# A change to a kernel

A Trainium2 kernel in raw Bass. Each change is traced through the code before it is run; then its result is given, and at the end why.

## The inputs

From the reference program:

~~~python
D_MODEL = 1024
BATCH = 1
SEQ = 256
DEPTH = 1
DEC_BATCH = 8
DEC_SEQ = 4
PAST_LEN = 2048
PAGE_SIZE = 128
HEAD_DIM = 64
N_ATT_HEADS = 12
ATT_WIDTH = N_ATT_HEADS * HEAD_DIM
CONV_GROUPS = 4
CONV_WIDTH = D_MODEL - ATT_WIDTH
CONV_K = 3
DILATION_PATTERNS = ((128, 1), (512, 4), (2048, 16))
WINDOW_MAX = max(w for w, _ in DILATION_PATTERNS)
Q_BLOCK = 128
ROPE_THETA = 10000.0
N_EXPERTS = 32
TOP_K = 4
D_FF = D_MODEL
SWIGLU_ALPHA = 1.702
SWIGLU_LIMIT = 7.0
MOE_BLOCK = 128
NORM_EPS = 1e-6
NEG_INF = -1e30
IN_PROJ_WIDTH = 3 * ATT_WIDTH + 3 * CONV_WIDTH
IN_SPLITS = (ATT_WIDTH, 2 * ATT_WIDTH, 3 * ATT_WIDTH,
             3 * ATT_WIDTH + CONV_WIDTH, 3 * ATT_WIDTH + 2 * CONV_WIDTH)
kernel_name = 'hybrid_dilated_attn_shortconv_moe_step'
_drawn_inputs = setup_inputs
def setup_inputs(seed: int = 0) -> dict:
    key = jax.random.key(seed)
    ks = jax.random.split(key, 32)
    f32 = jnp.float32
    wbuf = min(WINDOW_MAX, PAST_LEN)
    def nrm(k, shape, scale=1.0):
        return jax.random.normal(k, shape, f32) * scale
    L = DEPTH
    return {
        'x_prompt': nrm(ks[0], (BATCH, SEQ, D_MODEL)),
        'x_sample': nrm(ks[1], (DEC_BATCH, DEC_SEQ, D_MODEL)),
        'cache_k': nrm(ks[2], (L, DEC_BATCH, wbuf, N_ATT_HEADS, HEAD_DIM)),
        'cache_v': nrm(ks[3], (L, DEC_BATCH, wbuf, N_ATT_HEADS, HEAD_DIM)),
        'state_conv': nrm(ks[4], (L, DEC_BATCH, CONV_K - 1, CONV_WIDTH)),
        'c_prompt': nrm(ks[5], (BATCH, D_MODEL)),
        'c_sample': nrm(ks[6], (DEC_BATCH, D_MODEL)),
        'w_ada': nrm(ks[7], (L, D_MODEL, 6 * D_MODEL), D_MODEL ** -0.5),
        'b_ada': nrm(ks[8], (L, 6 * D_MODEL), 0.02),
        'g_norm_mix': 1.0 + nrm(ks[9], (L, D_MODEL), 0.02),
        'w_in': nrm(ks[10], (L, D_MODEL, IN_PROJ_WIDTH), D_MODEL ** -0.5),
        'conv_w': nrm(ks[11], (L, CONV_K, CONV_WIDTH), CONV_K ** -0.5),
        'g_attn_out': 1.0 + nrm(ks[12], (L, ATT_WIDTH), 0.02),
        'g_conv_out': 1.0 + nrm(ks[13], (L, CONV_WIDTH), 0.02),
        'w_out': nrm(ks[14], (L, D_MODEL, D_MODEL), D_MODEL ** -0.5),
        'g_norm_ffn': 1.0 + nrm(ks[15], (L, D_MODEL), 0.02),
        'w_router': nrm(ks[16], (L, D_MODEL, N_EXPERTS), D_MODEL ** -0.5),
        'b_router': nrm(ks[17], (L, N_EXPERTS), 0.01),
        'w_gate': nrm(ks[18], (L, N_EXPERTS, D_MODEL, D_FF), D_MODEL ** -0.5),
        'b_gate': nrm(ks[19], (L, N_EXPERTS, D_FF), 0.01),
        'w_up': nrm(ks[20], (L, N_EXPERTS, D_MODEL, D_FF), D_MODEL ** -0.5),
        'b_up': nrm(ks[21], (L, N_EXPERTS, D_FF), 0.01),
        'w_down': nrm(ks[22], (L, N_EXPERTS, D_FF, D_MODEL), D_FF ** -0.5),
        'b_down': nrm(ks[23], (L, N_EXPERTS, D_MODEL), 0.01),
        'g_final': 1.0 + nrm(ks[24], (D_MODEL,), 0.02),
    }
def setup_inputs(seed=0):
    import zlib
    import numpy as np
    out = dict(_drawn_inputs(seed))
    spreads = {}
    factors = {'g_conv_out': 3.043,
     'b_router': 4.713,
     'b_gate': 21.771,
     'b_up': 27.427,
     'b_down': 25.168,
     'g_final': 8.153,
     'g_attn_out': 3.022}
    for name, (base, spread) in spreads.items():
        noise = np.random.default_rng([zlib.crc32(name.encode()), seed]).standard_normal(out[name].shape)
        drawn = base * np.exp(spread * noise) if base else spread * noise
        out[name] = __import__('jax').numpy.asarray(drawn.astype(out[name].dtype))
    for name, factor in factors.items():
        out[name] = (out[name] * factor).astype(out[name].dtype)
    return out
~~~

## The kernel

This version passes the check below. Parts that the changes do not touch are left out, as marked.

~~~python
import math
from contextlib import ExitStack
import concourse.bass as bass
from concourse import mybir
F32 = mybir.dt.float32
I32 = mybir.dt.int32
U32 = mybir.dt.uint32
ALU = mybir.AluOpType
ACT = mybir.ActivationFunctionType
AX = mybir.AxisListType
ds = bass.ds
P = 128
D = 1024
KD = D // P
SEQ = 256
NSEQ = 8
TS = 4
NSAMP = NSEQ * TS
NT = SEQ + NSAMP
HEADS = 12
HD = 64
PAIRS = HEADS // 2
ATT = HEADS * HD
CONV = D - ATT
KA, KC = ATT // P, CONV // P
NIN = 3 * ATT + 3 * CONV
# ... lines 27 to 30 left out
NEG = -1e30
LIMIT = 7.0
ALPHA = 1.702
SCALE = HD ** -0.5
RECENT = 4
# ... lines 36 to 43 stand in the diff
IN_PIECES = NIN // 256
OUT_PIECES = D // 256
FRONT_PIECES = ADA_PIECES + IN_PIECES + OUT_PIECES
EXP_PIECES = 12
EARLY = 8
# ... lines 49 to 55 left out
def program(nc, x_prompt, x_sample, cache_k, cache_v, state_conv, c_prompt, c_sample,
# ... lines 57 to 61 left out
    with ctx:
        def sb(name, shape, dt=F32):
            return ctx.enter_context(nc.sbuf_tensor(name, shape, dt))
        def sem(name):
            return ctx.enter_context(nc.semaphore(name))
        ring = sb("ring", [P, SLOTS, PIECE])
        xT = sb("xT", [P, KD, NT])
        hT = sb("hT", [P, KD, NT])
        NA = (2 * CHUNKS * ATT) + 3 * 3 * ATT + KD * NT
        arena = sb("arena", [P, NA])
        def view(off, *shape):
            n = math.prod(shape)
            a = arena[:, off:off + n]
            if len(shape) == 2:
                a = a.rearrange("p (a b) -> p a b", b=shape[1])
            if len(shape) == 3:
                a = a.rearrange("p (a b c) -> p a b c", b=shape[1], c=shape[2])
            return a
        o_k, o_v = 0, CHUNKS * ATT
        o_z = 2 * CHUNKS * ATT
        o_s = o_z + 9 * ATT
        K = view(o_k, CHUNKS, ATT)
        V = view(o_v, CHUNKS, ATT)
        Z = view(o_z, 3, 3 * ATT)
        scratch = view(o_s, KD, NT)
        xtok = view(o_z, 3, D)
        crow = view(o_z + 3 * D, D)
        csig = view(o_v, D)
        vrows = view(o_z + 4 * D, P)
        srows = view(o_z + 4 * D + P, CONV)
        rstd = view(o_k, NT)
        rstd_c = view(o_k + NT, NT)
        rope1 = view(o_v, ATT)
        rope2 = view(o_v + ATT, ATT)
        BCU = view(o_s, 3 * KC, NT)
        CES = view(o_s + 3 * KC * NT, KC, NSEQ * 6)
        NCS = 2 + 2 * NSEQ
        CO = view(o_s + 3 * KC * NT + KC * NSEQ * 6, KC, NCS)
        COT = view(o_s + 3 * KC * NT + KC * NSEQ * 6 + KC * NCS, CONV)
# ... lines 101 to 108 stand in the diff
        ye = view(o, 3, D)
        brow = [view(o + D * b, D) for b in range(3)]
        o += 3 * D
        gate_rows, up_rows = view(o, D), view(o + D, D)
        o_y = o; o += 2 * D
# ... lines 114 to 143 left out
        xe = view(o_s, KD * NT)
        actT = hT[:, :, :].rearrange("p k n -> p (k n)")
        ytok = view(0, 3, D)
        ident = sb("ident", [P, P])
        ones = sb("ones", [P, P])
        vec = sb("vec", [P, 86])
        mods = sb("mods", [P, 48, 9])
        gs1 = sb("gs1", [P, KD, 9])
        gs2 = sb("gs2", [P, KD, 9])
# ... lines 153 to 163 stand in the diff
        ps = ctx.enter_context(nc.psum_tensor("ps", [P, 8, 512], F32))
        g_mix, g_ffn, g_fin = vec[:, 48:56], vec[:, 56:64], vec[:, 64:72]
        g_cat = vec[:, 72:80]
        taps = vec[:, 80:86]
        piece_in = [sem(f"piece_in{s}") for s in range(SLOTS)]
        pieces_used = sem("pieces_used")
        pe_passed = sem("pe_passed")
        in_rows = sem("in_rows")
        in_x = sem("in_x")
        in_tab = sem("in_tab")
        in_moe = sem("in_moe")
        k_in = [sem(f"k_in{c}") for c in range(CHUNKS)]
        v_in = sem("v_in")
        k_used = sem("k_used")
        v_used = sem("v_used")
        out_kv = sem("out_kv")
        out_end = sem("out_end")
        dve_step = sem("dve_step")
        (vec_T, vec_copied, x_T, x_copied, silu, c_T, c_copied, c_sig,
         ones_set, x_sq, cat_sq, x1_sq, x2_sq, x_ss, att_ss, conv_ss,
         x1_ss, x2_ss, x_std, att_std, conv_std, x1_std, x2_std, h_ready,
         rope_done, qk_samp_T, q_blocks_set, qk_T, qk_copied, conv_rows_T, conv_rows, conv_last,
# ... lines 186 to 189 left out
         bcu_made, bcu_copied, k_stored, conv_stored) = (sem(n) for n in (
            "vec_T", "vec_copied", "x_T", "x_copied", "silu", "c_T", "c_copied", "c_sig",
            "ones_set", "x_sq", "cat_sq", "x1_sq", "x2_sq", "x_ss", "att_ss", "conv_ss",
            "x1_ss", "x2_ss", "x_std", "att_std", "conv_std", "x1_std", "x2_std", "h_ready",
            "rope_done", "qk_samp_T", "q_blocks_set", "qk_T", "qk_copied", "conv_rows_T", "conv_rows", "conv_last",
            "conv_done", "p_scores_made", "p_masked", "p_max", "p_exped", "p_normed", "p_T", "p_T_copied",
            "p_out_made", "p_out_copied", "cat_ready", "x1_ready", "mix_made", "bias_T", "bias_copied", "h2_ready",
            "logits_made", "h2_T", "h2_copied", "selected", "places_made", "gates_T", "acc0_made", "counts_ready",
# ... lines 198 to 208 stand in the diff
        hot_T_made, hot_T_ready = sem("hot_T_made"), sem("hot_T_ready")
        gate_made, up_made, gate_copied, up_copied, gate_T, up_T = (sem(n) for n in (
            "gate_made", "up_made", "gate_copied", "up_copied", "gate_T", "up_T"))
        g_biased, g_clipped, g_sig, u_biased, u_clipped, glu, act_ready = (sem(n) for n in (
            "g_biased", "g_clipped", "g_sig", "u_biased", "u_clipped", "glu", "act_ready"))
        down_made, ye_ready = sem("down_made"), sem("ye_ready")
        comb_made, acc_ready = sem("comb_made"), sem("acc_ready")
        moe_zeros = sem("moe_zeros")
        counts = {}
        def step(ins, signal, by=1):
            ins.then_inc(signal, by)
            counts[signal.name] = counts.get(signal.name, 0) + by
            return counts[signal.name]
# ... lines 222 to 246 left out
        def bank_pair(b, w):
            return ps[:, b:b + 2, :].rearrange("p b c -> p (b c)")[:, 0:w]
        @block.sync
        def _(sp):
# ... lines 251 to 259 left out
            sp.dma_start(srows[0:2 * NSEQ, :], state_conv.rearrange("l b j c -> (l b j) c")).then_inc(in_rows, 16)
            sp.dma_start(ident[:, :], c_ident).then_inc(in_rows, 16)
            sp.dma_start(xtok[:, 0:2, :], x_prompt.rearrange("b (t p) d -> p (b t) d", p=P)).then_inc(in_x, 16)
            sp.dma_start(xtok[0:NSAMP, 2, :], x_sample.rearrange("b t d -> (b t) d")).then_inc(in_x, 16)
            for dst, src in ((rope[:, :, :, :], c_rope), (lcp[:, :], c_lcp), (lcs[:, :], c_lcs), (lcn[:, :, :], c_lcn)):
                sp.dma_start(dst, src).then_inc(in_tab, 16)
# ... lines 266 to 271 left out
            def load_k(s):
                for c in range(CHUNKS):
                    if (not isinstance(s, int) or s > 0) and c < RECENT:
                        sp.wait_ge(k_used, (s - 1) * CHUNKS + (c + 1 if c < RECENT - 1 else CHUNKS))
                    sp.dma_start(K[:, c, :], key_rows(cache_k, s, c)).then_inc(k_in[c], 16)
            def load_v(s):
                if not isinstance(s, int) or s > 0:
                    sp.wait_ge(v_used, s)
                for c in range(CHUNKS):
                    sp.dma_start(V[:, c, :], key_rows(cache_v, s, c)).then_inc(v_in, 16)
# ... lines 282 to 300 left out
            def expert_piece(e, j):
# ... lines 302 to 306 left out
                src = (w_gate, w_up, w_down)[j // 4][0, ds(e, 1), r:r + 256, :]
# ... lines 308 to 311 left out
            with sp.Fori(1, NSEQ) as s:
# ... lines 313 to 316 left out
            with sp.Fori(1, NEXP) as e:
# ... lines 318 to 320 left out
        def _(pool):
            pool.wait_ge(rope_done, 6)
            pool.wait_ge(z_copied, 27)
            zk, zv = Z[:, :, ATT:2 * ATT], Z[:, :, 2 * ATT:3 * ATT]
            pool.dma_start(k_prompt.rearrange("l b (t p) h e -> p (l b t) (h e)", p=P), zk[:, 0:2, :]).then_inc(k_stored, 16)
            pool.dma_start(k_sample.rearrange("l b t h e -> (l b t) (h e)"), zk[0:NSAMP, 2, :]).then_inc(k_stored, 16)
            pool.dma_start(v_prompt.rearrange("l b (t p) h e -> p (l b t) (h e)", p=P), zv[:, 0:2, :]).then_inc(out_kv, 16)
            pool.dma_start(v_sample.rearrange("l b t h e -> (l b t) (h e)"), zv[0:NSAMP, 2, :]).then_inc(out_kv, 16)
            pool.wait_ge(conv_rows, 1)
            pool.dma_start(conv_prompt.rearrange("l b j c -> (l b j) c"), COT[0:2, :]).then_inc(conv_stored, 16)
            pool.dma_start(conv_sample.rearrange("l b j c -> (l b j) c"), COT[2:NCS, :]).then_inc(conv_stored, 16)
# ... lines 332 to 338 stand in the diff
                             (brrow[0:1, :], b_router), (iota, c_iota), (tri, c_tri)):
                pool.dma_start(dst, src).then_inc(in_moe, 16)
            for t, (t0, tn) in enumerate(TOK_TILES):
                pool.wait_ge(y_copied, 2 * (t) + 2)
                dst = y_prompt[0, t0:t0 + P, :] if t < 2 else y_sample.rearrange("b t d -> (b t) d")
                pool.dma_start(dst, ytok[0:tn, t, :]).then_inc(out_end, 16)
            pool.wait_ge(out_end, 16 * 3)
        @block.tensor
        def _(te):
            tr = te.transpose
            def take_wait():
                te.sem_inc(pe_passed, 1)
            def mm(out, a, b, first, last):
                return te.matmul(out, a, b, start=first, stop=last)
            te.wait_ge(in_rows, 16 * 11)
            te.wait_ge(in_x, 32)
            tr(ps[:, 0, 0:86], vrows[0:86, :], ident[0:86, 0:86])
            for c in range(KC):
                last = tr(ps[:, 0, 96 + 16 * c:112 + 16 * c], srows[0:16, c * P:(c + 1) * P], ident[0:16, 0:16])
            step(last, vec_T)
# ... lines 359 to 416 left out
            for hp in range(PAIRS):
                b = 7 if hp % 2 == 0 else 0
                if hp == 1:
                    te.wait_ge(q_blocks_set, 1)
                if hp >= 2:
                    te.wait_ge(qk_copied, hp - 2 + 1)
                for i in range(4):
                    src = Z[:, i % 2, (i // 2) * ATT + hp * P:(i // 2) * ATT + (hp + 1) * P]
# ... lines 425 to 427 left out
            te.wait_ge(qk_copied, PAIRS - 1 + 1)
# ... lines 429 to 431 left out
            def p_scores(h):
                hp, a = h // 2, HD * (h % 2)
# ... lines 434 to 443 left out
            for h in range(HEADS):
                if h + 1 < HEADS:
                    p_scores(h + 1)
                hp, a = h // 2, HD * (h % 2)
# ... lines 448 to 450 left out
                for i in range(3):
                    last = tr(ps[:, 3 + h % 2, i * P:(i + 1) * P], pP[h % 2][:, i * P:(i + 1) * P], ident[:, :])
                step(last, p_T)
# ... lines 454 to 456 left out
                ob = 5 + h % 2
                v0 = 2 * ATT + h * HD
                mm(ps[a:a + HD, ob, 0:P], Z[:, 0, v0:v0 + HD], pPT[h % 2][:, 0:P], True, True)
                for i in range(2):
                    last = mm(ps[a:a + HD, ob, P:2 * P], Z[:, i, v0:v0 + HD],
# ... lines 462 to 537 stand in the diff
            te.wait_ge(cat_ready, KD)
            for c in range(KD):
                n = ADA_PIECES + IN_PIECES + c // 2
                arrived(te, n)
                w = slot_w(n)
# ... lines 543 to 545 left out
                for k in range(KD):
                    last = mm(ps[:, b, 0:NT], w[:, k, (c % 2) * P:(c % 2 + 1) * P], hT[:, k, :], k == 0, k == KD - 1)
                last.then_inc(pieces_used if c % 2 else mix_made, 1)
            te.wait_ge(in_moe, 16 * 7)
            for j in range(2):
                for k in range(KD):
                    last = tr(ps[:, 0, j * 256 + k * 32:j * 256 + (k + 1) * 32], brow[j][0:NEXP, k * P:(k + 1) * P],
                              ident[0:NEXP, 0:NEXP])
            step(last, bias_T)
# ... lines 555 to 605 left out
            def tokens_by_weights(e, x, pieces, b, m, wait_pieces, made, by, wait_x=None):
                w = KD * m
                for k in range(KD):
# ... lines 609 to 614 left out
                    for half in range(parts(m)):
                        wc = min(w, 512)
                        for q in range(P // m):
                            c0 = q * w + half * 512
# ... lines 619 to 679 left out
            def expert(e, first, last):
                n = count(e)
                by_width(te, n, lambda N: gate_up(e, N))
                if not last:
                    n1 = count(e + 1)
                    if not first:
                        te.wait_ge(hot_T_ready, UNITS * e)
                        take_wait()
                    by_width(te, n1, lambda N: gather(e + 1, N))
                by_width(te, n, lambda N: rows_T(e, N, len(slot_tiles(N)) - 1))
                if not last:
                    te.wait_ge(xe_ready, KD * e + 2 * KD)
                    take_wait()
                if not first:
# ... lines 694 to 696 left out
                    take_wait()
                by_width(te, n, lambda N: (hot_T(e, N), down(e, N)))
            expert(0, True, False)
            with te.Fori(1, NEXP - 1) as e:
# ... lines 701 to 706 left out
            for t, (t0, tn) in enumerate(TOK_TILES):
                for j in range(2):
                    for k in range(4):
                        last = tr(ps[0:tn, 1 + 2 * t + j, k * P:(k + 1) * P], hT[:, 4 * j + k, t0:t0 + tn], ident[:, :])
                    step(last, y_T)
        @block.vector
        def _(ve):
            def go(ins, signal=dve_step):
                ve.wait_ge(signal, step(ins, signal))
            def TT(out, a, b, op):
# ... lines 717 to 723 stand in the diff
            go(ve.tensor_copy(cst[:, :], ps[:, 0, 96:128]), vec_copied)
            ve.wait_ge(c_sig, 1)
            go(TT(crow[0:9, :], crow[0:9, :], csig[0:9, :], ALU.mult), silu)
            ve.wait_ge(c_T, 1)
            go(ve.tensor_copy(cT[:, :, :], ps[:, 1, 0:128].rearrange("p (k c) -> p k c", c=16)[:, :, 0:9]), c_copied)
            def recip(r, std):
                ve.wait_ge(std, 1)
                go(ve.reciprocal(r, r))
# ... lines 732 to 735 left out
            go(TT(hT[:, :, :], xT[:, :, :], bc_k(rstd), ALU.mult))
# ... lines 737 to 739 left out
            for gs, g, f in ((gs1, g_mix, 8), (gs2, g_ffn, 32)):
                go(ve.scalar_tensor_tensor(gs[:, :, :], mods[:, f:f + 8, :], 1.0,
                                           g.unsqueeze(2).to_broadcast([P, KD, 9]), ALU.add, ALU.mult))
            def samp(t):
                return t[:, :, SEQ:NT].rearrange("p k (s t) -> p k s t", t=TS)
            def per_seq(m):
                return m.unsqueeze(3).to_broadcast([P, KD, NSEQ, TS])
            def modulate(gs, f, name):
                for k in range(KD):
                    go(ve.tensor_scalar(hT[:, k, 0:SEQ], hT[:, k, 0:SEQ], gs[:, k, 0:1], mods[:, f + k, 0:1],
                                        ALU.mult, ALU.add))
                go(TT(samp(hT), samp(hT), per_seq(gs[:, :, 1:9]), ALU.mult))
                go(TT(samp(hT), samp(hT), per_seq(mods[:, f:f + 8, 1:9]), ALU.add), name)
            modulate(gs1, 0, h_ready)
            ve.wait_ge(in_tab, 16 * 4)
            for part in range(2):
                ve.wait_ge(z_copied, 3 * (3 * part + 2) + 3)
                for t, (t0, tn) in enumerate(TOK_TILES):
                    x = Z[0:tn, t, part * ATT:(part + 1) * ATT].rearrange("p (h e) -> p h e", e=HD)
                    r1 = rope1[0:tn, :].rearrange("p (h e) -> p h e", e=HD)
                    r2 = rope2[0:tn, :].rearrange("p (h e) -> p h e", e=HD)
                    H = HD // 2
                    def table(i, e0, n):
                        return rope[0:tn, t, i, e0:e0 + n].unsqueeze(1).to_broadcast([tn, HEADS, n])
                    go(TT(r1, x, table(0, 0, HD), ALU.mult))
                    go(TT(r2[:, :, 0:H], x[:, :, H:HD], table(1, 0, H), ALU.mult))
# ... lines 766 to 774 stand in the diff
            go(TT(ces[:, :, :, 2:6], samp(BCU[:, 2:4, :]), samp(BCU[:, 4:6, :]), ALU.mult))
            go(TT(BCU[:, 4:6, 0:SEQ], BCU[:, 2:4, 0:SEQ], BCU[:, 4:6, 0:SEQ], ALU.mult))
            go(ve.tensor_copy(CO[:, :, 0:2], BCU[:, 4:6, SEQ - 2:SEQ]))
            go(ve.tensor_copy(CO[:, :, 2:NCS].rearrange("p c (s j) -> p c s j", j=2), ces[:, :, :, 4:6]), conv_last)
            for c in range(KC):
                w = [taps[:, KC * j + c:KC * j + c + 1] for j in range(3)]
                y, cu = hT[:, KA + c, 0:SEQ], BCU[:, 4 + c, 0:SEQ]
                go(ve.tensor_scalar(y, cu, w[2], None, ALU.mult))
                for j in (1, 0):
                    d = 2 - j
                    go(ve.scalar_tensor_tensor(y[:, d:SEQ], cu[:, 0:SEQ - d], w[j], y[:, d:SEQ], ALU.mult, ALU.add))
                y = hT[:, KA + c, SEQ:NT].rearrange("p (s t) -> p s t", t=TS)
                go(ve.tensor_scalar(y, ces[:, c, :, 2:6], w[2], None, ALU.mult))
                for j in (1, 0):
                    go(ve.scalar_tensor_tensor(y, ces[:, c, :, j:j + 4], w[j], y, ALU.mult, ALU.add))
            go(TT(hT[:, KA:KD, :], hT[:, KA:KD, :], BCU[:, 0:2, :], ALU.mult), conv_done)
            blocks = ((0, 128), (128, 256))
            def p_mask(h):
# ... lines 793 to 796 left out
                go(ve.scalar_tensor_tensor(b, ps[:, 1 + h % 2, 0:384], SCALE, lcp[:, :], ALU.mult, ALU.add), p_masked)
                for i, (c0, cn) in enumerate(blocks):
                    go(ve.tensor_reduce(stat[:, 4 * (h % 2) + i:4 * (h % 2) + i + 1], b[:, c0:c0 + cn], AX.X, ALU.max,
                                        negate=True), p_max)
            def p_norm(h):
                b, s = pP[h % 2], stat[:, 4 * (h % 2) + 2:4 * (h % 2) + 4]
                ve.wait_ge(p_exped, 2 * (h) + 2)
                go(ve.reciprocal(s, s))
                for i, (c0, cn) in enumerate(blocks):
                    go(ve.tensor_scalar(b[:, c0:c0 + cn], b[:, c0:c0 + cn], s[:, i:i + 1], None, ALU.mult), p_normed)
            p_mask(0)
            for h in range(HEADS):
                if h + 1 < HEADS:
# ... lines 810 to 854 stand in the diff
            recip(rstd_c, conv_std)
            for k in range(KD):
                go(ve.scalar_tensor_tensor(hT[:, k, :], hT[:, k, :], g_cat[:, k:k + 1],
                                           rstd if k < KA else rstd_c, ALU.mult, ALU.mult), cat_ready)
            def residual(k, src, f, name):
                go(ve.scalar_tensor_tensor(xT[:, k, 0:SEQ], src[:, 0:SEQ], mods[:, f + k, 0:1], xT[:, k, 0:SEQ],
                                           ALU.mult, ALU.add))
                t = tmp32
                go(TT(t.rearrange("p (s t) -> p s t", t=TS), src[:, SEQ:NT].rearrange("p (s t) -> p s t", t=TS),
                      mods[:, f + k, 1:9].unsqueeze(2).to_broadcast([P, NSEQ, TS]), ALU.mult))
                go(TT(xT[:, k, SEQ:NT], xT[:, k, SEQ:NT], t, ALU.add), name)
            tmp32 = gs1[:, 0:4, :].rearrange("p a b -> p (a b)")[:, 0:NSAMP]
# ... lines 867 to 916 left out
            def one_hot_gated(e, N):
                for i, (s0, m) in enumerate(slot_tiles(N)):
# ... lines 919 to 927 left out
                    TT(hg, hg, one(G, e).to_broadcast([P, 3, P]), ALU.mult).then_inc(onehot_g, unit(N))
            def copy_up(e, N, i):
                m = slot_tiles(N)[i][1]
                ve.wait_ge(up_made, UNITS * e + unit(N) * (i + 1))
                ve.tensor_copy(up_rows[:, 0:KD * m], bank_pair(2, KD * m)).then_inc(up_copied, unit(N))
            def swiglu(e, N, i):
# ... lines 934 to 939 left out
                def bias(t, p):
                    t = one(t[:, 4 * p:4 * p + 4, :] if nq == 1 else t, e)
                    return t.rearrange("p (q c) o -> p c q o", q=nq).to_broadcast([P, w // P, nq, m])
                for p in range(parts(m)):
# ... lines 944 to 947 left out
                    TT(r(tg[:, 0:w]), r(ps[:, p, 0:w]), bias(bgT, p), ALU.add).then_inc(g_biased, by)
# ... lines 949 to 951 left out
                    TT(r(tu[:, 0:w]), r(ps[:, 2 + p, 0:w]), bias(buT, p), ALU.add).then_inc(u_biased, by)
# ... lines 953 to 955 left out
                    TT(sg[:, 0:w], sg[:, 0:w], tg[:, 0:w], ALU.mult).then_inc(glu, by)
# ... lines 957 to 992 left out
        def _(se):
            def go(ins, signal):
                se.wait_ge(signal, step(ins, signal))
            def copy(out, in_, signal):
                return step(se.copy(out, in_), signal)
# ... lines 998 to 1027 left out
            for hp in range(PAIRS):
                se.wait_ge(qk_T, hp + 1)
                b = 7 if hp % 2 == 0 else 0
                dst = Z[:, 0:2, :].rearrange("p t (i c) -> p i t c", i=3)[:, 0:2, :, hp * P:(hp + 1) * P]
                copy(dst, ps[:, b, :].rearrange("p (i t c) -> p i t c", i=2, t=2), qk_copied)
            se.wait_ge(conv_rows_T, 1)
            copy(COT[0:NCS, :], ps[0:NCS, 0, 0:CONV], conv_rows)
            blocks = ((0, 128), (128, 256))
            def p_exp(h):
                b = pP[h % 2]
                se.wait_ge(p_max, 2 * (h) + 2)
                for i, (c0, cn) in enumerate(blocks):
                    s = 4 * (h % 2)
                    step(se.activation(b[:, c0:c0 + cn], b[:, c0:c0 + cn], ACT.Exp, bias=stat[:, s + i:s + i + 1],
                                          accum_out=stat[:, s + 2 + i:s + 3 + i]), p_exped)
            p_exp(0)
            for h in range(HEADS):
                if h + 1 < HEADS:
                    p_exp(h + 1)
                hp, a = h // 2, HD * (h % 2)
                se.wait_ge(p_T, h + 1)
# ... lines 1049 to 1086 stand in the diff
            se.wait_ge(x1_ready, KD - 1 + 1)
            squares(xT, x1_sq)
            std(rstd2, 1, D, x1_ss, x1_std)
            se.wait_ge(moe_zeros, 1)
            for i in range(6):
# ... lines 1092 to 1094 left out
                copy(h2tok[0:tn, t, j * 512:(j + 1) * 512], ps[0:tn, 3 + i % 4, :], h2_copied)
            for t, (t0, tn) in enumerate(TOK_TILES):
                se.wait_ge(gates_less_max, t + 1)
                step(se.activation(gates[0:tn, t, :], gates[0:tn, t, :], ACT.Exp, accum_out=gsum[0:tn, t:t + 1]), gates_exp)
            se.wait_ge(places_made, 1)
            copy(GT[0:NEXP, :], ps[0:NEXP, 1, 0:NT], gates_T)
            for c in range(KD):
                se.wait_ge(acc0_made, c + 1)
                copy(acc[:, c, :], ps[:, c % 2, 0:NT], acc_ready)
# ... lines 1104 to 1107 left out
            def copy_x(e, N):
                n = gather_width(N)
                per = 512 // n
                for g in range(0, KD, per):
                    se.wait_ge(gathered, KD * e + g + per)
                    se.copy(xe[:, g * n:(g + per) * n], ps[:, 6 + (g // per) % 2, 0:per * n]).then_inc(xe_ready, per)
            def copy_gate(e, N, i):
                m = slot_tiles(N)[i][1]
                se.wait_ge(gate_made, UNITS * e + unit(N) * (i + 1))
                se.copy(gate_rows[:, 0:KD * m], bank_pair(0, KD * m)).then_inc(gate_copied, unit(N))
# ... lines 1118 to 1124 left out
            def copy_hot(e, N):
                for i, (s0, m) in enumerate(slot_tiles(N)):
                    se.wait_ge(hot_T_made, UNITS * e + unit(N) * (i + 1))
                    for q in range(P // m):
                        r = slice(q * m, (q + 1) * m)
                        se.copy(bd_tile(m, i)[r, q, :], ps[r, 6 + i % 2, 0:NT]).then_inc(hot_T_ready, unit(N) * m // P)
            def copy_y(e, N):
                for i, (s0, m) in enumerate(slot_tiles(N)):
                    se.wait_ge(down_made, UNITS * e + unit(N) * (i + 1))
                    se.copy(ye[:, i, 0:KD * m], bank_pair(4, KD * m)).then_inc(ye_ready, unit(N))
# ... lines 1135 to 1162 left out
_OUTS = [(1, SEQ, D), (NSEQ, TS, D), (1, 1, SEQ, HEADS, HD), (1, 1, SEQ, HEADS, HD), (1, 1, 2, CONV),
         (1, NSEQ, TS, HEADS, HD), (1, NSEQ, TS, HEADS, HD), (1, NSEQ, 2, CONV)]
def constants():
    import numpy as np
    def log_count(dist):
        n = sum(((dist >= 0) & (dist <= w) & (dist % d == 0)).astype(np.int64) for w, d in ((128, 1), (512, 4), (2048, 16)))
        return np.where(n > 0, np.log(np.maximum(n, 1)), NEG).astype(np.float32)
    out = {"c_ident": np.eye(P, dtype=np.float32),
           "c_tri": np.triu(np.ones((P, P), np.float32), 1),
           "c_iota": np.broadcast_to(np.arange(NT, dtype=np.float32), (P, NT))}
    half = HD // 2
    inv = np.float32(10000.0) ** (-np.arange(half, dtype=np.float32) / np.float32(half))
    rope = np.zeros((P, 3, 2, HD), np.float32)
    for t in range(3):
        pos = P * t + np.arange(P) if t < 2 else PAST + np.arange(P) % TS
        ang = pos.astype(np.float32)[:, None] * inv[None, :]
        cos, sin = np.cos(ang), np.sin(ang)
        rope[:, t, 0] = np.concatenate([cos, cos], 1)
        rope[:, t, 1] = np.concatenate([-sin, sin], 1)
# ... lines 1182 to 1193 stand in the diff
    return out
def kernel(**inputs):
    import numpy as np
    import concourse.bacc as bacc
    from concourse.bass_utils import run_bass_kernel_spmd
    nc = bacc.Bacc("TRN2", target_bir_lowering=False, num_devices=1)
    arrays, args = {}, []
    for name, a in [(n, inputs[n]) for n in _INS] + list(constants().items()):
        a = np.ascontiguousarray(a)
# ... lines 1203 to 1209 left out
~~~

## The check

Each version is built for the chip and then run in the instruction-level simulator with its race detector on. The run must end, and the outputs must be finite and agree with the reference within bounds. A version can fail by a data race, a semaphore race, a deadlock, NaN or inf, wrong values, a read of memory that it has not written, or a refusal by the build. The simulator fills memory that was never written with NaN and refuses most reads of bytes that still belong to an earlier tile.

## Change 1, to the kernel above

~~~diff
--- before.py
+++ after.py
@@ -36,8 +36,10 @@
 CHUNKS = RECENT + (PAST - 512) // 16 * 4 // P
 KEYS = CHUNKS * P
 NEWCHUNK = CHUNKS
-ROWS = HEADS * TS
-COLS = PAIRS * 8
+SETS = 4
+HPS = HEADS // SETS
+QR = HPS * TS
+HALF_D = CHUNKS - 2
 SLOTS = 12
 PIECE = KD * 256
 ADA_PIECES = 6 * D // 256
@@ -101,8 +103,11 @@
         pP = [view(o_s + 384 * b, 384) for b in range(2)]
         pPT = [view(o_s + 768 + 384 * b, 384) for b in range(2)]
         KT = [view(o_s + ATT * b, PAIRS, P) for b in range(2)]
-        ST = view(o_s + 2 * ATT, CHUNKS + 1, COLS)
         sP = view(o_z + 2 * 3 * ATT, KEYS + NSAMP)
+        PT = view(o_z, CHUNKS + 1, P)
+        qb = view(o_z + (CHUNKS + 1) * P, 8, 32)
+        o_sb = view(o_z + (CHUNKS + 1) * P + 256, HPS * HD)
+        qb_all = view(o_z + 3 * ATT, NSEQ, 8 * QR)
         o = 0
         h2tok = view(o, 3, D); o += 3 * D
         acc = view(o, KD, NT); o += KD * NT
@@ -153,11 +158,10 @@
         cT = sb("cT", [P, KD, 9])
         rope = sb("rope", [P, 3, 2, HD])
         lcp = sb("lcp", [P, 384])
-        lcs = sb("lcs", [ROWS, KEYS])
-        lcn = sb("lcn", [ROWS, NSEQ, NSAMP])
-        qblk = sb("qblk", [P, PAIRS, NSEQ, 8])
+        lcs = sb("lcs", [P, KEYS])
+        lcn = sb("lcn", [P, NSEQ, NSAMP])
+        qTs = sb("qTs", [P, PAIRS, NSAMP])
         kTs = sb("kTs", [P, PAIRS, NSAMP])
-        PT = sb("PT", [P, CHUNKS + 1, COLS])
         cst = sb("cst", [P, 2 * NSEQ * KC])
         stat = sb("stat", [P, 16])
         eps = sb("eps", [P, 1])
@@ -198,11 +202,10 @@
             "gates_less_max", "gates_exp", "x2_ready", "y_ready", "y_T", "y_copied", "z_made", "z_copied",
             "bcu_made", "bcu_copied", "k_stored", "conv_stored"))
         kt_copied_a, kt_copied_d = sem("kt_copied_a"), sem("kt_copied_d")
-        st_made, st_copied = sem("st_made"), sem("st_copied")
-        s_made, s_masked, s_neg, s_exp, s_sum, s_ready = (sem(n) for n in (
-            "s_made", "s_masked", "s_neg", "s_exp", "s_sum", "s_ready"))
-        pt_made, pt_copied, o_copied = (sem(n) for n in (
-            "pt_made", "pt_copied", "o_copied"))
+        st_made, qb_zero, qb_made, qb_ready, s_made, s_masked, s_neg, s_exp, s_recip = (sem(n) for n in (
+            "st_made", "qb_zero", "qb_made", "qb_ready", "s_made", "s_masked", "s_neg", "s_exp", "s_recip"))
+        pt_made, pt_copied, o_scaled, o_T, o_copied = (sem(n) for n in (
+            "pt_made", "pt_copied", "o_scaled", "o_T", "o_copied"))
         onehot, onehot_g = sem("onehot"), sem("onehot_g")
         hot_copies = sem("hot_copies")
         gathered, xe_ready = sem("gathered"), sem("xe_ready")
@@ -332,7 +335,7 @@
             pool.wait_ge(k_stored, 16 * 2)
             pool.wait_ge(out_kv, 16 * 2)
             pool.wait_ge(conv_stored, 16 * 2)
-            pool.wait_ge(o_copied, 2 * NSEQ)
+            pool.wait_ge(o_copied, 2 * HPS * NSEQ)
             for dst, src in ((brow[0][0:NEXP, :], b_gate[0]), (brow[1][0:NEXP, :], b_up[0]),
                              (brow[2][0:NEXP, :], b_down[0]),
                              (wr, w_router[0].rearrange("(k p) e -> p k e", p=P)),
@@ -462,76 +465,93 @@
                               pPT[h % 2][:, (1 + i) * P:(2 + i) * P], i == 0, i == 1)
                 step(last, p_out_made)
             te.wait_ge(p_out_copied, HEADS)
-            te.wait_ge(conv_rows, 1)
-            te.wait_ge(q_blocks_set, 1)
             def keys_T(s, c):
                 te.wait_ge(k_in[c], 16 * (s + 1))
-                n = CHUNKS * s + c
-                if not isinstance(s, int) or n >= 2:
-                    te.wait_ge(kt_copied_a, n - 1)
-                    te.wait_ge(kt_copied_d, n - 1)
-                b = 2 * KB(c)
+                if c >= 2:
+                    te.wait_ge(kt_copied_a, CHUNKS * s + c - 1)
+                    if c >= 4:
+                        te.wait_ge(kt_copied_d, HALF_D * s + c - 3)
+                elif not isinstance(s, int) or s > 0:
+                    te.wait_ge(kt_copied_a, CHUNKS * s)
+                    te.wait_ge(kt_copied_d, HALF_D * s)
+                b = 2 * (c % 2)
                 for hp in range(PAIRS):
                     last = tr(ps[:, b + hp // 4, (hp % 4) * P:(hp % 4 + 1) * P], K[:, c, hp * P:(hp + 1) * P], ident[:, :])
                 last.then_inc(k_used, 1)
-            def KB(c):
-                return c % 2
-            def q_blocks(s, hp):
-                if isinstance(s, int):
-                    return qblk[:, hp, s, :]
-                return qblk[:, hp, ds(s, 1), :].rearrange("p o c -> p (o c)")
-            def front(s):
+            def scores_of(out, keys):
+                for o in range(2):
+                    for j in range(SETS):
+                        half, jp = divmod(j, 2)
+                        last = mm(out(j), qb[:, 2 * j + o, :], keys(3 * half + jp + o), o == 0, o == 1)
+                return last
+            def scores(s, c):
+                te.wait_ge(kt_copied_a, CHUNKS * s + c + 1)
+                if c >= 2:
+                    te.wait_ge(kt_copied_d, HALF_D * s + c - 1)
+                if c == 0:
+                    te.wait_ge(qb_ready, s + 1)
+                    if not isinstance(s, int) or s > 0:
+                        te.wait_ge(s_masked, 3 * s)
+                    take_wait()
+                b, c0 = 5 + c // 4, (c % 4) * P
+                scores_of(lambda j: ps[32 * j:32 * j + 32, b, c0:c0 + P],
+                          lambda hp: KT[c % 2][:, hp, :]).then_inc(st_made, 1)
+            def scores_new():
+                scores_of(lambda j: ps[32 * j:32 * j + 32, 6, 384:384 + NSAMP],
+                          lambda hp: kTs[:, hp, :]).then_inc(s_made, 1)
+            def probs_T(s):
+                te.wait_ge(s_exp, s + 1)
                 if not isinstance(s, int) or s > 0:
-                    te.wait_ge(st_copied, 2 * s)
-                    te.wait_ge(kt_copied_a, CHUNKS * s)
-                    te.wait_ge(kt_copied_d, CHUNKS * s)
-                for c in range(CHUNKS + 1):
-                    if c < CHUNKS:
-                        keys_T(s, c)
+                    te.wait_ge(o_copied, 2 * HPS * s)
+                take_wait()
+                for c in range(CHUNKS):
+                    tr(ps[:, 4 + 3 * (c // 4), (c % 4) * P:(c % 4 + 1) * P], sP[:, c * P:(c + 1) * P], ident[:, :])
+                tr(ps[0:NSAMP, 7, 384:512], sP[:, KEYS:KEYS + NSAMP], ident[:, :]).then_inc(pt_made, 1)
+            def values(s):
+                te.wait_ge(v_in, 16 * CHUNKS * (s + 1))
+                te.wait_ge(pt_copied, 3 * s + 3)
+                take_wait()
+                w = HPS * HD
+                for c in range(CHUNKS):
+                    for j in range(SETS):
+                        mm(ps[32 * j:32 * j + 32, 4, 0:w], PT[:, c, 32 * j:32 * j + 32],
+                           V[:, c, w * j:w * j + w], c == 0, False)
+                for j in range(SETS):
+                    last = mm(ps[32 * j:32 * j + 32, 4, 0:w], PT[0:NSAMP, CHUNKS, 32 * j:32 * j + 32],
+                              Z[0:NSAMP, 2, 2 * ATT + w * j:2 * ATT + w * j + w], False, True)
+                last.then_inc(v_used, 1)
+            def outputs_T(s):
+                te.wait_ge(o_scaled, s + 1)
+                take_wait()
+                for i in range(HPS):
+                    for a in range(2):
+                        last = mm(ps[a * HD:(a + 1) * HD, 7, i * P:(i + 1) * P], o_sb[:, i * HD:(i + 1) * HD],
+                                  ident[:, :], True, True)
+                last.then_inc(o_T, 1)
+            for c in range(CHUNKS):
+                keys_T(0, c)
+                if c >= 1:
+                    scores(0, c - 1)
+            scores(0, CHUNKS - 1)
+            scores_new()
+            def sequence(s):
+                for c in range(CHUNKS):
+                    keys_T(s + 1, c)
                     if c >= 1:
-                        n = CHUNKS * s + c
-                        te.wait_ge(kt_copied_a, n)
-                        te.wait_ge(kt_copied_d, n)
-                        for hp in range(PAIRS):
-                            last = mm(ps[:, 4, (c - 1) * COLS + 8 * hp:(c - 1) * COLS + 8 * hp + 8],
-                                      KT[KB(c - 1)][:, hp, :], q_blocks(s, hp), True, True)
-                        last.then_inc(st_made, 1)
-                for hp in range(PAIRS):
-                    last = mm(ps[0:NSAMP, 4, CHUNKS * COLS + 8 * hp:CHUNKS * COLS + 8 * hp + 8],
-                              kTs[:, hp, :], q_blocks(s, hp), True, True)
-                last.then_inc(st_made, 1)
-                te.wait_ge(st_copied, 2 * s + 2)
-                if not isinstance(s, int) or s > 0:
-                    te.wait_ge(s_masked, 3 * s)
-                    take_wait()
-                for c in range(CHUNKS):
-                    tr(ps[0:ROWS, 5 + c // 4, (c % 4) * P:(c % 4 + 1) * P], ST[:, c, :], ident[:, :])
-                tr(ps[0:ROWS, 6, 384:416], ST[0:NSAMP, CHUNKS, :], ident[0:NSAMP, 0:NSAMP]).then_inc(s_made, 1)
-            def back(s):
-                te.wait_ge(s_ready, s + 1)
-                if not isinstance(s, int) or s > 0:
-                    te.wait_ge(o_copied, 2 * s)
-                    take_wait()
-                for c in range(CHUNKS):
-                    tr(ps[:, 7, c * COLS:(c + 1) * COLS], sP[0:ROWS, c * P:(c + 1) * P], ident[0:ROWS, 0:ROWS])
-                tr(ps[0:NSAMP, 7, CHUNKS * COLS:(CHUNKS + 1) * COLS], sP[0:ROWS, KEYS:KEYS + NSAMP],
-                   ident[0:ROWS, 0:ROWS]).then_inc(pt_made, 1)
-                te.wait_ge(v_in, 16 * CHUNKS * (s + 1))
-                te.wait_ge(pt_copied, 2 * s + 2)
-                for hp in range(PAIRS):
-                    out = ps[:, 7, 384 + 8 * hp:384 + 8 * hp + 8]
-                    for c in range(CHUNKS):
-                        mm(out, V[:, c, hp * P:(hp + 1) * P], PT[:, c, 8 * hp:8 * hp + 8], c == 0, False)
-                    last = mm(out, Z[0:NSAMP, 2, 2 * ATT + hp * P:2 * ATT + (hp + 1) * P],
-                              PT[0:NSAMP, CHUNKS, 8 * hp:8 * hp + 8], False, True)
-                last.then_inc(v_used, 1)
-            front(0)
-            front(1)
-            back(0)
+                        scores(s + 1, c - 1)
+                    if c == 3:
+                        probs_T(s)
+                    if c == 4:
+                        values(s)
+                scores(s + 1, CHUNKS - 1)
+                scores_new()
+                outputs_T(s)
+            sequence(0)
             with te.Fori(1, NSEQ - 1) as s:
-                front(s + 1)
-                back(s)
-            back(NSEQ - 1)
+                sequence(s)
+            probs_T(NSEQ - 1)
+            values(NSEQ - 1)
+            outputs_T(NSEQ - 1)
             te.wait_ge(cat_sq, KD // 2)
             sumsq(scratch, range(KA), 0, att_ss)
             sumsq(scratch, range(KA, KD), 1, conv_ss)
@@ -717,7 +737,6 @@
                 return ve.tensor_tensor(out, a, b, op)
             go(ve.memset(ones[:, :], 1.0))
             go(ve.memset(eps[:, :], EPS), ones_set)
-            go(ve.memset(qblk[:, :, :, :], 0.0))
             ve.wait_ge(vec_T, 1)
             go(ve.tensor_copy(vec[:, :], ps[:, 0, 0:86]))
             ces = CES.rearrange("p c (s j) -> p c s j", j=6)
@@ -766,9 +785,7 @@
                     go(TT(r2[:, :, H:HD], x[:, :, 0:H], table(1, H, H), ALU.mult))
                     go(TT(x, r1, r2, ALU.add), rope_done)
             ve.wait_ge(qk_samp_T, 1)
-            q6 = ps[:, 0, 0:192].rearrange("p (h s t) -> p h s t", h=PAIRS, t=TS)
-            go(ve.tensor_copy(qblk[0:HD, :, :, 0:TS], q6[0:HD]))
-            go(ve.tensor_copy(qblk[HD:P, :, :, TS:2 * TS], q6[HD:P]))
+            go(ve.tensor_copy(qTs[:, :, :], ps[:, 0, 0:192].rearrange("p (h n) -> p h n", h=PAIRS)))
             go(ve.tensor_copy(kTs[:, :, :], ps[:, 0, 192:384].rearrange("p (h n) -> p h n", h=PAIRS)), q_blocks_set)
             ve.wait_ge(bcu_copied, 6)
             go(ve.tensor_copy(ces[:, :, :, 0:2], cst[:, :].rearrange("p (c s j) -> p c s j", c=KC, j=2)))
@@ -810,45 +827,64 @@
                     p_mask(h + 1)
                 p_norm(h)
             ve.wait_ge(p_out_made, HEADS - 1 + 1)
-            def v_front(s):
-                for c in range(CHUNKS):
-                    ve.wait_ge(k_used, CHUNKS * s + c + 1)
-                    if not isinstance(s, int) or CHUNKS * s + c >= 2:
-                        ve.wait_ge(st_made, st_before(s, c))
-                    ve.tensor_copy(KT[c % 2][:, 4:6, :], ps[:, 2 * (c % 2) + 1, 0:256].rearrange("p (h n) -> p h n", h=2)) \
-                        .then_inc(kt_copied_d, 1)
+            go(ve.memset(qb, 0.0), qb_zero)
+            go(ve.memset(qb_all, 0.0), qb_zero)
+            blocks_all = qb_all.rearrange("p s (b j o r) -> p s b (j o) r", b=2, j=2, o=2)
+            for jp in range(2):
+                for i in range(HPS):
+                    lp, a = divmod(3 * jp + i, 2)
+                    r = slice(a * HD, (a + 1) * HD)
+                    q = qTs[r, :, :].rearrange("p (b k) (s t) -> p b k s t", b=2, t=TS)[:, :, lp, :, :]
+                    step(ve.tensor_copy(blocks_all[r, :, :, 2 * jp + lp - jp, TS * i:TS * i + TS],
+                                        q.rearrange("p b s t -> p s b t")), qb_made)
+            def v_keys(s, c):
+                ve.wait_ge(k_used, CHUNKS * s + c + 1)
+                ve.tensor_copy(KT[c % 2][:, 0:4, :], ps[:, 2 * (c % 2), :].rearrange("p (h n) -> p h n", h=4)) \
+                    .then_inc(kt_copied_d, 1)
+            def v_mask(s):
                 ve.wait_ge(s_made, s + 1)
                 if not isinstance(s, int) or s > 0:
                     ve.wait_ge(pt_made, s)
-                n = s if isinstance(s, int) else ds(s, 1)
                 new = lcn[:, s, :] if isinstance(s, int) else lcn[:, ds(s, 1), :].rearrange("p o n -> p (o n)")
-                for dst, src, tab in ((sP[0:ROWS, 0:512], ps[0:ROWS, 5, :], lcs[:, 0:512]),
-                                      (sP[0:ROWS, 512:KEYS], ps[0:ROWS, 6, 0:KEYS - 512], lcs[:, 512:KEYS]),
-                                      (sP[0:ROWS, KEYS:KEYS + NSAMP], ps[0:ROWS, 6, 384:416], new)):
+                for dst, src, tab in ((sP[:, 0:512], ps[:, 5, :], lcs[:, 0:512]),
+                                      (sP[:, 512:KEYS], ps[:, 6, 0:KEYS - 512], lcs[:, 512:KEYS]),
+                                      (sP[:, KEYS:KEYS + NSAMP], ps[:, 6, 384:416], new)):
                     ve.scalar_tensor_tensor(dst, src, SCALE, tab, ALU.mult, ALU.add).then_inc(s_masked, 1)
                 ve.wait_ge(s_masked, 3 * s + 3)
-                ve.tensor_reduce(stat[0:ROWS, 8:9], sP[0:ROWS, :], AX.X, ALU.max, negate=True).then_inc(s_neg, 1)
-            def st_before(s, c):
-                return (CHUNKS + 1) * s + c - 1 if c >= 2 else (CHUNKS + 1) * s
-            def v_norm(s):
+                ve.tensor_reduce(stat[:, 8:9], sP, AX.X, ALU.max, negate=True).then_inc(s_neg, 1)
+            def v_scale(s):
                 ve.wait_ge(s_exp, s + 1)
-                ve.reciprocal(stat[0:ROWS, 10:11], stat[0:ROWS, 9:10]).then_inc(s_sum, 1)
-                ve.wait_ge(s_sum, s + 1)
-                ve.tensor_scalar(sP[0:ROWS, :], sP[0:ROWS, :], stat[0:ROWS, 10:11], None, ALU.mult).then_inc(s_ready, 1)
-            def v_back(s):
+                ve.reciprocal(stat[:, 10:11], stat[:, 9:10]).then_inc(s_recip, 1)
+                ve.wait_ge(s_recip, s + 1)
                 ve.wait_ge(v_used, s + 1)
-                o = ps[:, 7, 384:432].rearrange("p (h a t) -> p h a t", h=PAIRS, a=2)
-                c = slice(SEQ + 4 * s, SEQ + 4 * s + 4) if isinstance(s, int) else ds(4 * s + SEQ, 4)
-                for a in range(2):
-                    ve.tensor_copy(hT[a * HD:(a + 1) * HD, 0:PAIRS, c], o[a * HD:(a + 1) * HD, :, a, :]).then_inc(o_copied, 1)
-            v_front(0)
-            v_norm(0)
-            with ve.Fori(0, NSEQ - 1) as s:
-                v_front(s + 1)
-                v_norm(s + 1)
-                v_back(s)
-            v_back(NSEQ - 1)
-            ve.wait_ge(o_copied, 2 * NSEQ)
+                ve.tensor_scalar(o_sb, ps[:, 4, 0:HPS * HD], stat[:, 10:11], None, ALU.mult).then_inc(o_scaled, 1)
+            def v_outputs(s):
+                ve.wait_ge(o_T, s + 1)
+                n = slice(SEQ + 4 * s, SEQ + 4 * s + 4) if isinstance(s, int) else ds(4 * s + SEQ, 4)
+                for jp in range(2):
+                    for i in range(HPS):
+                        lp, a = divmod(3 * jp + i, 2)
+                        r = slice(a * HD, (a + 1) * HD)
+                        src = ps[r, 7, i * P:(i + 1) * P].rearrange("p (b j r) -> p b j r", b=2, j=2)
+                        dst = hT[r, 0:PAIRS, n].rearrange("p (b k) t -> p b k t", b=2)
+                        ve.tensor_copy(dst[:, :, lp, :], src[:, :, jp, TS * i:TS * i + TS]).then_inc(o_copied, 1)
+            for c in range(2, CHUNKS):
+                v_keys(0, c)
+            def sequence(s):
+                v_mask(s)
+                for c in range(2, CHUNKS):
+                    v_keys(s + 1, c)
+                    if c == 4:
+                        v_scale(s)
+                v_outputs(s)
+            sequence(0)
+            with ve.Fori(1, NSEQ - 1) as s:
+                sequence(s)
+            v_mask(NSEQ - 1)
+            v_scale(NSEQ - 1)
+            v_outputs(NSEQ - 1)
+            ve.wait_ge(o_copied, 2 * HPS * NSEQ)
+            ve.wait_ge(out_kv, 16 * 2)
             go(ve.memset(bd_all, 0.0))
             go(ve.memset(h2tok[:, 2, :], 0.0), moe_zeros)
             recip(rstd, att_std)
@@ -1049,38 +1085,50 @@
                 copy(pPT[h % 2], ps[:, 3 + h % 2, 0:384], p_T_copied)
                 se.wait_ge(p_out_made, h + 1)
                 copy(hT[a:a + HD, hp, 0:SEQ], ps[a:a + HD, 5 + h % 2, 0:SEQ], p_out_copied)
-            def st_before(s, c):
-                return (CHUNKS + 1) * s + c - 1 if c >= 2 else (CHUNKS + 1) * s
-            def a_front(s):
-                for c in range(CHUNKS):
-                    se.wait_ge(k_used, CHUNKS * s + c + 1)
-                    if not isinstance(s, int) or CHUNKS * s + c >= 2:
-                        se.wait_ge(st_made, st_before(s, c))
-                    se.copy(KT[c % 2][:, 0:4, :], ps[:, 2 * (c % 2), :].rearrange("p (h n) -> p h n", h=4)) \
-                        .then_inc(kt_copied_a, 1)
-                se.wait_ge(st_made, (CHUNKS + 1) * s + CHUNKS + 1)
+            def a_q_blocks(s):
+                if isinstance(s, int):
+                    src = qb_all[:, s, :]
+                else:
+                    src = qb_all[:, ds(s, 1), :].rearrange("p o n -> p (o n)")
                 if not isinstance(s, int) or s > 0:
                     se.wait_ge(s_made, s)
-                se.copy(ST[:, 0:CHUNKS, :], ps[:, 4, 0:CHUNKS * COLS].rearrange("p (c n) -> p c n", n=COLS)) \
-                    .then_inc(st_copied, 1)
-                se.copy(ST[0:NSAMP, CHUNKS, :], ps[0:NSAMP, 4, CHUNKS * COLS:(CHUNKS + 1) * COLS]).then_inc(st_copied, 1)
+                se.copy(qb[:, :, 0:QR], src.rearrange("p (g r) -> p g r", r=QR)).then_inc(qb_ready, 1)
+            def a_keys(s, c):
+                se.wait_ge(k_used, CHUNKS * s + c + 1)
+                b = 2 * (c % 2)
+                if c < 2:
+                    se.copy(KT[c % 2], bank_pair(b, ATT).rearrange("p (h n) -> p h n", n=P)).then_inc(kt_copied_a, 1)
+                else:
+                    se.copy(KT[c % 2][:, 4:6, :], ps[:, b + 1, 0:256].rearrange("p (h n) -> p h n", h=2)) \
+                        .then_inc(kt_copied_a, 1)
             def a_exp(s):
                 se.wait_ge(s_neg, s + 1)
-                se.activation(sP[0:ROWS, :], sP[0:ROWS, :], ACT.Exp, bias=stat[0:ROWS, 8:9],
-                              accum_out=stat[0:ROWS, 9:10]).then_inc(s_exp, 1)
-            def a_back(s):
+                se.activation(sP, sP, ACT.Exp, bias=stat[:, 8:9], accum_out=stat[:, 9:10]).then_inc(s_exp, 1)
+            def a_probs(s):
                 se.wait_ge(pt_made, s + 1)
-                se.copy(PT[:, 0:CHUNKS, :], ps[:, 7, 0:CHUNKS * COLS].rearrange("p (c n) -> p c n", n=COLS)).then_inc(pt_copied, 1)
-                se.copy(PT[0:NSAMP, CHUNKS, :], ps[0:NSAMP, 7, CHUNKS * COLS:(CHUNKS + 1) * COLS]).then_inc(pt_copied, 1)
+                se.copy(PT[:, 0:4, :], ps[:, 4, :].rearrange("p (c n) -> p c n", n=P)).then_inc(pt_copied, 1)
+                se.copy(PT[:, 4:CHUNKS, :], ps[:, 7, 0:384].rearrange("p (c n) -> p c n", n=P)).then_inc(pt_copied, 1)
+                se.copy(PT[0:NSAMP, CHUNKS, :], ps[0:NSAMP, 7, 384:512]).then_inc(pt_copied, 1)
+            se.wait_ge(qb_zero, 2)
+            se.wait_ge(qb_made, 2 * HPS)
+            a_q_blocks(0)
+            for c in range(CHUNKS):
+                a_keys(0, c)
+            def sequence(s):
+                a_q_blocks(s + 1)
+                for c in range(CHUNKS):
+                    a_keys(s + 1, c)
+                    if c == 1:
+                        a_exp(s)
+                    if c == 3:
+                        a_probs(s)
+            sequence(0)
+            with se.Fori(1, NSEQ - 1) as s:
+                sequence(s)
+            a_exp(NSEQ - 1)
+            a_probs(NSEQ - 1)
+            se.wait_ge(o_copied, 2 * HPS * NSEQ)
             se.wait_ge(conv_stored, 16 * 2)
-            a_front(0)
-            a_exp(0)
-            with se.Fori(0, NSEQ - 1) as s:
-                a_front(s + 1)
-                a_back(s)
-                a_exp(s + 1)
-            a_back(NSEQ - 1)
-            se.wait_ge(o_copied, 2 * NSEQ)
             squares(hT, cat_sq)
             std(rstd, 0, ATT, att_ss, att_std)
             std(rstd_c, 1, CONV, conv_ss, conv_std)
@@ -1182,12 +1230,12 @@
     out["c_rope"] = rope
     q, k = np.arange(P)[:, None], np.arange(P)[None, :]
     out["c_lcp"] = np.concatenate([log_count(q - k), log_count(q + P - k), log_count(q - k)], 1)
-    t = np.arange(ROWS)[:, None] % TS
+    t = np.arange(P)[:, None] % TS
     p = np.arange(P)
     key = [PAST - 512 + c * P + p for c in range(RECENT)] + \
           [((c * P + p) // 4) * 16 + p % 4 for c in range(CHUNKS - RECENT)]
     out["c_lcs"] = log_count(PAST + t - np.concatenate(key)[None, :])
-    new = np.full((ROWS, NSEQ, NSAMP), NEG, np.float32)
+    new = np.full((P, NSEQ, NSAMP), NEG, np.float32)
     for s in range(NSEQ):
         new[:, s, TS * s:TS * s + TS] = log_count(t - np.arange(TS)[None, :])
     out["c_lcn"] = new
~~~

### Trace

1. Hunks in order.
   - Constants: `SETS=4`, `HPS=3`, `QR=12`, `CHUNKS=7`, `KEYS=896`, `HALF_D=5`; `ROWS` and `COLS` go.
   - Arena: `ST` goes; `PT`, `qb`, `o_sb`, `qb_all` become views over `Z`.
   - SBUF: `lcs`, `lcn` get 128 rows; `qblk` and the old `PT` go; `qTs` is added.
   - Semaphores: `st_copied`, `s_sum`, `s_ready` go; `qb_zero`, `qb_made`, `qb_ready`, `s_recip`, `o_scaled`, `o_T` come.
   - Pool: waits for `o_copied` 2·3·8 = 48.
   - Tensor: scores straight into banks 5 and 6, probabilities in 4 and 7, values in 4, outputs in 7; waits on `conv_rows` and `q_blocks_set` dropped.
   - Vector: `qblk` memset gone, `qTs` copy, block building, new per-sequence functions, a wait on `out_kv`.
   - Scalar: `a_q_blocks`, `a_keys`, `a_exp`, `a_probs`; `conv_stored` wait moved later.
   - Constants function: 128 rows.

2. Space and overlap. Per partition, `qTs` adds 768 bytes while `qblk` (1536) and `PT` (1536) leave, so SBUF shrinks. Each `Z` row is 2304 words: q at 0, k at 768, v at 1536. `PT` takes words 0:1024 of row 0, `qb` 1024:1280, `o_sb` 1280:1472; all below v at 1536. `qb_all` takes 8·96 = 768 words of row 1, its q. `sP` takes 928 words of row 2 as before, with more partitions. Values still read the v columns intact.

3. Does anything still use the overlaid q and k? Prompt scores read them transposed on PE. The vector engine waits for `p_out_made` 12 before `ve.memset(qb, 0.0)`, and the last value matmul follows every `p_scores` in PE order; the Trainium skill's TensorE page says matmuls complete in program order. The prompt key stores precede the scalar overwrite under left-out waits. For `sP`, sample-key bytes 768:928 on partitions 0:32 were already overwritten before; that wait is also unseen.

4. Query layout. Set j = 2b+jp holds heads 3j to 3j+2. `divmod(3 * jp + i, 2)` gives for jp=0: (0,0),(0,1),(1,0); for jp=1: (1,1),(2,0),(2,1). The slot `2*jp+lp-jp` means o = lp-jp, which is 0,0,1 and 0,1,1. Scores pair `qb[:, 2*j+o, :]` with key pair `3*half+jp+o` = 3b+lp. These agree. Destination and source of each copy are both [64, 8, 2, 4]. Padding columns 12:32 of `qb` are zeroed, and the scalar engine waits `qb_zero` 2 and `qb_made` 6 before the first copy, so PE reads no unwritten word.

5. Score matmuls: K=128, M=32, output starts 0, 32, 64, 96, permitted column tiles. Could `first_mm` of one set wipe another's partial? The PSUM page makes the zero region bank by quadrant, so o=0 for four sets and then o=1 is independent per quadrant. A later chunk in the same bank clears only bits of finished columns. Chunk 6 ends at column 384, where the 32 new keys begin.

6. `KT` reuse: the waits on `st_made` vanished from both copying engines. For c=2, PE issues `keys_T(0)`, `keys_T(1)`, `scores(0)`, `keys_T(2)`; `k_used` = 3 therefore comes after `scores(0)` has read `KT[0]`. Across sequences, `keys_T(s+1,0)` follows `scores(s,6)`, the last user of `KT[0]`. PE order closes both.

7. Transpose banks. For s=1, c=5: waits are `kt_copied_a` 11 (seven plus chunks 0 to 3) and `kt_copied_d` 7 (five plus chunks 2 and 3). Both cover chunk 3, whose banks 2 and 3 are reused. For c=0 and 1 at s=1, 7 and 5 cover all earlier copies. Scores at c=2 wait `a` 10 and `d` 6: chunk 2 included. Vector reads bank 2(c%2), scalar the next one, so no shared bank; for c<2 scalar alone reads both.

8. `te.wait_ge(conv_rows, 1)` disappeared: may `keys_T(0,0)` write bank 0 while scalar still reads it? The conv copy precedes every `p_out_copied` copy on ScalarE, whose queue is strict FIFO by the Trainium skill, and PE waits for 12 of those. No printed PE line names the earlier copy by its own count, so a residue of doubt stays here. `q_blocks_set` is already awaited at `hp == 1`.

9. Sequence 0, for deadlock. PE: key transposes and scores for 1; at c=3 `probs_T(0)` wants `s_exp` 1; scalar gives it after `a_keys(1,1)`, vector having finished `v_mask(0)`. At c=4 `values` wants `pt_copied` 3, produced after `a_keys(1,3)`, which needs only the earlier `keys_T(1,3)`. Vector runs keys 2, 3, 4, then waits `v_used` 1; values needs no copy beyond chunk 3. Keys 5 and 6 follow, then `outputs_T`. `load_v(1)` waits `v_used` 1, which needs K of sequence 1; the old front(1)-before-back(0) order needed the same, but the order of the SP loop's calls is left out. Middle s=3 and tail s=7 have matching indices: the loops run 1 to 6, and 7 is peeled on all three engines.

10. Banks 4 to 7. `scores(s+1,0)` waits `s_masked` 3(s+1), so banks 5 and 6 were read. `probs_T(s)` waits `o_copied` 6s for bank 7; bank 4 was read before `o_scaled`, awaited by `outputs_T(s-1)`. Values overwrite bank 4 only after three `pt_copied`. Outputs overwrite bank 7 after the same copies. No conflict.

11. Reused buffers. `qb` is rewritten after `s_made` s, when its last scores ended. `PT` is rewritten after `pt_made`, behind `values(s-1)`. `o_sb` is rewritten after `v_used` s+1, behind `outputs_T(s-1)`. `sP` waits `pt_made` s. `stat` 8 and 9: vector awaited `s_exp` and `s_recip` before the next mask.

12. Values. Rows 32j+4i+t meet V columns 192j:192j+192, heads 3j onward. `o_sb` scales all rows by the reciprocal; normalising after a linear product is equal. `outputs_T` puts block i transposed on both halves; the vector copy takes column 32(2b+jp)+4i+t into head pair 3b+lp, half a. Masks depend on row%4, and 32j is a multiple of 4. Pad rows have zero scores and finite exponentials, never selected.

13. End. `o_copied` reaches 6·8 = 48, matching pool, vector and scalar. `out_kv` 32 comes from pool's two stores, independent of vector's later work. The moved `conv_stored` wait still precedes `squares(hT, cat_sq)`; `KT` ends at word 1536 and `COT` begins at 1860, so nothing needs it sooner.

14. Weighing. No failing line was found. The riskiest new access is the bank 0 write in `keys_T(0,0)`, closed by `te.wait_ge(p_out_copied, HEADS)` with scalar order; next is `KT` reuse, closed by PE order on `k_used`. If it failed, a reported race would come first. A pass is forecast.

Verdict before the run: it passes the check (chance of passing: 82 in 100).

### Result

The version passed the check.

## Why change 1 passed

A near version failed with a data race:

~~~text
RaceCondition: Single-core race (core 0)
WRITE(arena) without proper synchronization with prior op READ(arena) that updates conv_stored to 16, but this WRITE only waited on conv_stored >= 0. The prior op is SDMA packets on SWDGE queue 0 (qPoolDynamic) engines 0,1 (#4 on engine 0).
Prior Instruction I-301 :  PL DMACopy wait:S[conv_rows]>=1 out=[dt.float32@out_4_set:[[256, 2], [1, 256]]] in=[dt.float32@arena_set+19524:[[19968, 2], [1, 256]]] queue=qPoolDynamic mode=Copy oob_is_err=True cce_op=AluOpType.bypass single_packet=False ant_dge_precooked=False  update:S[conv_stored]+=16
[cut]
~~~

From that version to this one:

~~~diff
--- before.py
+++ after.py
@@ -1129,4 +1129,5 @@
             a_probs(NSEQ - 1)
             se.wait_ge(o_copied, 2 * HPS * NSEQ)
+            se.wait_ge(conv_stored, 16 * 2)
             squares(hT, cat_sq)
             std(rstd, 0, ATT, att_ss, att_std)
~~~

The easiest place to break was the wait that this change moved. `COT` starts 1728 + 96 + 36 = 1860 words into `o_s` and runs to 2116. `scratch` covers words 0 to 2304 of the same base, so it includes `COT`, which the Pool queue's stores to `conv_prompt` and `conv_sample` may still be reading.

In the old kernel `ST` lay at words 1536 to 1920, over part of `COT`. ScalarE therefore waited for `conv_stored` before `a_front(0)`. The change removes `ST`, and `KT` ends at 1536, so the wait can stand later, after the last `o_copied` wait and before `squares(hT, cat_sq)`.

The near version lacks only `se.wait_ge(conv_stored, 16 * 2)` there. Its message names I-301, reading `arena_set+19524`. The code gives `o_s` = 10752 + 6912 = 17664, and 17664 + 1860 = 19524, so I-301 is the `COT[0:2, :]` store. The write that waited for `conv_stored >= 0` is likely one of the `squares` writes to `scratch`; the message is cut and the helper's body is left out. Two stores of 16 make the required 32.

The deciding rule comes from the message and the code. The Trainium skill's DMA page agrees: only the full semaphore count says that a transfer has finished. No run on a chip is shown.

The trace in hindsight. The forecast was right. Step 13 decided it: it saw that the moved wait still precedes `squares(hT, cat_sq)` and that `KT` (to 1536) stays clear of `COT` (from 1860). It did not say that `scratch` covers `COT`, and step 14 ranked the bank 0 write and `KT` reuse above this access.

One unit in step 3 is false: the sample-key range 768:928 counts 4-byte words of row 2, not bytes. The recounts of 48, 11 and 7, 10 and 6, and 928 words hold.

Steps 3 and 9 rested on left-out lines: the `k_stored` waits and the order of the SP loop's calls. The pass settles, for the simulator, the open doubts on the sample keys, bank 0 and the load order.

To carry over. When a buffer is removed and the wait that guarded its overlay is moved or dropped, list every later writer of the same arena words and check that each still follows the full completion count of the DMA that reads them.
